# A change to a kernel

A Trainium2 kernel in Tile. Each change is traced through the code before it is run; then its result is given, and at the end why.

## The inputs

From the reference program:

~~~python
D_MODEL = 1024
BATCH = 1
SEQ = 512
DEPTH = 1
DEC_BATCH = 8
DEC_SEQ = 8
PAST_LEN = 1024
PAGE_SIZE = 128
ATTN_GROUPS = ((128, 1), (512, 4), (2048, 16))
N_GROUPS = 3
HEADS_PER_GROUP = 4
ATTN_HEAD_DIM = 128
N_ATTN_HEADS = N_GROUPS * HEADS_PER_GROUP
ATTN_QKV_W = N_ATTN_HEADS * ATTN_HEAD_DIM
ATTN_OUT_W = HEADS_PER_GROUP * ATTN_HEAD_DIM
BAND_BLOCK = 128
HG_EXPAND = 128
HG_HEADS = D_MODEL // HG_EXPAND
HG_DK = HG_EXPAND
HG_DV = D_MODEL // HG_HEADS
HG_W = HG_HEADS * HG_DK
HG_CHUNK = 64
D_FF = 4 * D_MODEL
SPLITS = [ATTN_QKV_W, 2 * ATTN_QKV_W, 3 * ATTN_QKV_W,
          3 * ATTN_QKV_W + HG_W, 3 * ATTN_QKV_W + 2 * HG_W, 3 * ATTN_QKV_W + 3 * HG_W,
          3 * ATTN_QKV_W + 4 * HG_W, 3 * ATTN_QKV_W + 4 * HG_W + D_MODEL]
N_IN = 3 * ATTN_QKV_W + 4 * HG_W + 2 * D_MODEL
DN_ALPHA = (2 * DEPTH) ** 0.25
DN_BETA = (8 * DEPTH) ** -0.25
LN_EPS = 1e-5
RMS_EPS = 1e-6
kernel_name = "hybrid_dilated_attn_hgrn2_decoder_step"
F32 = jnp.float32
~~~

The reference program's inputs, by name, type and shape:

~~~text
x_prompt: float32 [1, 512, 1024]
x_sample: float32 [8, 8, 1024]
c_prompt: float32 [1, 1024]
c_sample: float32 [8, 1024]
cache_kv_w128: float32 [1, 8, 128, 2, 4, 128]
cache_kv_w512: float32 [1, 8, 512, 2, 4, 128]
cache_kv_w2048: float32 [1, 8, 1024, 2, 4, 128]
state_hgrn: float32 [1, 8, 8, 128, 128]
w_ada: float32 [1, 1024, 6144]
b_ada: float32 [1, 6144]
w_in: float32 [1, 1024, 10752]
lb_param: float32 [2, 1024]
hg_norm_w: float32 [1, 128]
w_branch_a: float32 [1, 512, 1024]
w_branch_b: float32 [1, 1024, 1024]
w_out: float32 [1, 1024, 1024]
ln1_g: float32 [1, 1024]
ln1_b: float32 [1, 1024]
w_up: float32 [1, 1024, 4096]
b_up: float32 [1, 4096]
w_down: float32 [1, 4096, 1024]
b_down: float32 [1, 1024]
ln2_g: float32 [1, 1024]
ln2_b: float32 [1, 1024]
~~~

## The kernel

This version passes the check below. Parts that the changes do not touch are left out, as marked.

~~~python
import math
from collections import deque
from contextlib import ExitStack
import numpy as np
import concourse.bass as bass
import concourse.tile as tile
from concourse import mybir
from concourse._compat import with_exitstack
F32 = mybir.dt.float32
F32R = mybir.dt.float32r
U8 = mybir.dt.uint8
AF = mybir.ActivationFunctionType
OP = mybir.AluOpType
AX = mybir.AxisListType
D = 1024
KT = D // 128
NP = 512
NB = 8
NTK = 8
NS = NB * NTK
NT = NP + NS
HF = NT // 2
NH = 4
DIL = (1, 4, 16)
CACHE = (128, 512, 1024)
NEG = -1.0e30
ALPHA = 2.0 ** 0.25
LN_EPS = 1e-5
# ... lines 29 to 39 stand in the diff
TRD = 900
LND = 1200
APART = 6
LNQ = 3200
NPG = 64
AHEAD_K = 8
LN2 = 2500
# ... lines 47 to 53 stand in the diff
    i = np.arange(128)[:, None]
    j = np.arange(128)[None, :]
    c[:, C_ID:C_ID + 128] = np.eye(128, dtype=np.float32)
    st = 128 + i - np.arange(256)[None, :]
    c[:, C_M0:C_M0 + 256] = np.where((st >= 0) & (st <= 128), -st, NEG)
    c[:, C_M1:C_M1 + 128] = np.where(i >= j, -4.0 * (i - j), NEG)
    c[:, C_M2:C_M2 + 128] = np.where((i >= j) & ((i - j) % 4 == 0), -4.0 * (i - j), NEG)
# ... lines 61 to 66 stand in the diff
            if g == 0:
                steps = 128 + t - j[0]
                ok = j[0] >= t
            elif g == 1:
                steps = 128 + t // 4 - j[0]
# ... lines 72 to 75 left out
            c[p, C_SBC + g * 128:C_SBC + (g + 1) * 128] = np.where(
                ok, -sl * (DIL[g] * steps).astype(np.float32), np.float32(NEG))
        for p in range(128):
            h, t, b = p // 32, p // 4 % 8, p % 4
            for e in range(2):
                row = np.full(64, NEG, np.float32)
                for t2 in range(t + 1):
# ... lines 83 to 92 stand in the diff
    for n, h in enumerate(LEVELS):
        if h == 0:
            m[:, n] = i == j
        else:
            m[:, n] = (j // h == i // h + 1) & ((i // h) % 2 == 0)
    return c, m
class Engine:
    done, read, clock = {}, {}, {}
    top = 0.0
# ... lines 102 to 104 left out
    def enter(self, outs, ins, cost, latency=0.0, size=0):
        c = Engine
# ... lines 107 to 123 left out
    def when(cls, t):
        end, _, lat = cls.done.get(t.tensor.name, (0.0, None, 0.0))
        return end + lat
    def __getattr__(self, op):
        f = getattr(self.eng, op)
        def call(out, *args, **kw):
# ... lines 130 to 146 left out
            else:
                end = self.enter(outs, aps, self.fixed + self.rate * out.free_size(), 60.0)
                Engine.top = max(Engine.top, end)
            return f(out, *args, **kw)
        return call
class Side:
    def __init__(self, classes, rho):
        self.cls = [deque(c) for c in classes]
        self.of = {n: i for i, c in enumerate(classes) for n in c}
        self.turn = list(self.of)
        self.lanes = {n: deque() for n in self.of}
        self.ready = {n: 0.0 for n in self.of}
        self.rho = list(rho)
        self.credit = [0.0] * len(classes)
    @property
    def now(self):
        return Engine.clock["PE"]
    def add(self, lane, gen):
        self.lanes[lane].append(gen)
    def busy(self, lanes=None):
        return any(self.lanes[n] for n in (lanes or self.lanes))
    def run(self, n):
        Engine.top = 0.0
        try:
            c, d = next(self.lanes[n][0])
        except StopIteration:
            self.lanes[n].popleft()
# ... lines 174 to 180 stand in the diff
            self.ready[n] = self.now + d
    def pump(self, main):
        for i, cls in enumerate(self.cls):
            self.credit[i] = min(self.credit[i] + main * self.rho[i], 2500.0)
            for _ in range(len(cls)):
                n = cls[0]
                cls.rotate(-1)
                if self.credit[i] > 0 and self.lanes[n] and self.ready[n] <= self.now:
                    self.run(n)
    def drain(self, lanes=None, until=None):
        names = [n for n in self.turn if lanes is None or n in lanes]
        while any(self.lanes[n] for n in names) and not (until and until()):
            self.run(min((n for n in names if self.lanes[n]), key=lambda n: self.ready[n]))
@with_exitstack
def decoder_step(ctx, tc, I, O):
    nc = tc.nc
    consts = ctx.enter_context(tc.tile_pool(name="consts", bufs=1))
    pages = ctx.enter_context(tc.tile_pool(name="pages", bufs=NPG))
    raw = ctx.enter_context(tc.tile_pool(name="raw", bufs=NRAW))
    small = ctx.enter_context(tc.tile_pool(name="small", bufs=2))
    dram = ctx.enter_context(tc.tile_pool(name="dram", bufs=1, space=bass.MemoryType.DRAM))
    psum = ctx.enter_context(tc.tile_pool(name="psum", bufs=2, space=bass.MemoryType.PSUM))
    ctx.enter_context(tc.manual_schedule())
    Engine.done, Engine.read, Engine.clock = {}, {}, {"DMA": 0.0}
    V, A = Engine(nc.vector, "DVE", 65.0, 1.05), Engine(nc.scalar, "ACT", 90.0, 0.84)
    G, PE, SP = Engine(nc.gpsimd, "POOL", 60.0, 1.85), Engine(nc.tensor, "PE", 0.0, 0.0), Engine(nc.sync, "SP", 0.0, 0.0)
    side = Side((("p", "r", "n", "a"), ("s",)), (RHO_P, RHO_S))
    def page(shape, name, dtype=F32):
        return pages.tile(shape, dtype, name=name, tag="page")
    def bank(shape, tag, bufs=2):
        return psum.tile(shape, F32, name=tag, tag=tag, bufs=bufs)
    def tiny(shape, name, bufs=2):
        return small.tile(shape, F32, name=name, tag=name, bufs=bufs)
# ... lines 214 to 216 left out
    ident = consts.tile([128, 128], F32, name="ident")
    SP.dma_start(ident, I["cst"][:, C_ID:C_ID + 128])
    cst = consts.tile([128, C_END - 128], F32, name="cst")
# ... lines 220 to 233 left out
    def unit(src, row0, nk, col0, W, blocks, tok=False):
        units.append(dict(src=src, row0=row0, nk=nk, col0=col0, W=W, blocks=blocks, slots=[], w={}, tok=tok))
# ... lines 236 to 254 left out
        return sum(kk for _, kk, _ in u["slots"]) == u["nk"]
# ... lines 256 to 258 left out
    def split(u, j):
        load_more()
        if not loaded(u):
            side.drain(("a",))
# ... lines 263 to 285 left out
    def split_slot(u, j, s):
        k0, kk, t = u["slots"][s]
        hi, lo = u["w"].setdefault(j, ([], []))
        for k in range(0, kk, 4):
            src = t[:, k:k + 4, j * 128:(j + 1) * 128]
# ... lines 291 to 293 left out
            V.tensor_sub(lo[-1], src, hi[-1])
    def mm_part(w, nk, xs, h, ps, ks):
# ... lines 296 to 298 left out
        for k in ks:
            for m, (ww, xi) in enumerate(seq):
                PE.matmul(ps, ww[k // 4][:, k % 4], xs[xi][k][:, h * HF:(h + 1) * HF],
                          start=(k == 0 and m == 0), stop=(k == nk - 1 and m == 2))
                n += 1
                if n % 8 == 0 and n < 3 * len(ks):
                    side.pump(8 * 123.0)
    def mm_half(w, nk, xs, h, ps):
        mm_part(w, nk, xs, h, ps, range(nk))
    TERMS = ((0, 0), (1, 0), (0, 1))
    def rows_of(c):
        return 128 if c < 4 else NS
    def nothing(k):
        pass
    def mm_tokens(w, xs, toks, ks, before=nothing, cols=slice(0, 512), tag="lin", n=128):
        ps = bank([n, 512], tag)[:, cols]
        for k in ks:
            before(k)
            for m, (xi, wi) in enumerate(TERMS):
                PE.matmul(ps, toks(xs[xi][k]), w[k][wi][:, cols], start=(k == ks[0] and m == 0),
                          stop=(k == ks[-1] and m == 2))
            if k % 2 and k < ks[-1]:
                side.pump(6 * 219.0)
        return ps
# ... lines 323 to 335 stand in the diff
            for k in ks:
                u["w"].pop(k)
            if j > 5:
                blk["after"](u.pop("out"))
    def run_block(u, j):
        blk = u["blocks"][j]
        if u["tok"]:
            return run_tokens(u, j)
        for h in range(2):
            ps = bank([128, HF], "lin")
            mm_half(u["w"][j], u["nk"], blk["x"], h, ps)
            blk["evac"](h, ps)
            side.pump(8 * 123.0)
        u["w"].pop(j)
        if blk.get("after"):
            blk["after"]()
    def hv(t, h):
        return t[:, h * HF:(h + 1) * HF]
    cT = consts.tile([128, KT, 32], F32, name="cT")
    G.memset(cT, 0.0)
    csg = consts.tile([72, 128], F32, name="csg")
    A.activation(csg, ctile, AF.Tanh, scale=0.5)
    V.scalar_tensor_tensor(csg, csg, 1.0, ctile, op0=OP.add, op1=OP.mult)
    V.tensor_scalar(csg, csg, 0.5, None, op0=OP.mult)
    pv = bank([128, 256], "tr")
    PE.transpose(pv[:, 128:200], csg, ident[:72, :72])
    PE.transpose(pv[:, 0:128], vecs, ident)
    V.tensor_copy(cT[:, :, 0:9], pv[:, 128:200].rearrange("p (k n) -> p k n", n=9))
    vT = consts.tile([128, 128], F32, name="vT")
# ... lines 365 to 370 left out
    V.tensor_scalar(hnw, vcol(V_HN, 0), 0.5, None, op0=OP.mult)
# ... lines 372 to 384 left out
        units.append(dict(src=I["w_ada"][0], row0=0, nk=8, col0=s * 512, W=512, blocks=[None], slots=[], w={}, ada=s, tok=False))
    def ada_load(s):
        wk = [page([128, 2, 256], "wada") for _ in range(KT)]
        for k in range(KT):
            src = I["w_ada"][0][k * 128:(k + 1) * 128, 0:2048].rearrange("p (a c) -> p a c", a=2)
            SP.dma_start(wk[k], src[:, :, s * 256:(s + 1) * 256])
        return [w.rearrange("p a c -> p (a c)") for w in wk]
    def ada(s, wk=None, u=None):
# ... lines 393 to 399 left out
        pa = bank([128, 512], "tr")
# ... lines 401 to 408 left out
        pm = bank([128, 4, 128], "tr")
# ... lines 410 to 418 left out
        V.tensor_add(m, mt, b.to_broadcast(list(mt.shape)))
# ... lines 420 to 424 left out
    def msam(part, k):
        return mod[:, part * 8 + k, 1:9][:, :, None].to_broadcast([128, NB, NTK])
    def sm(ap):
        return ap.rearrange("p (b t) -> p b t", t=NTK)
    w_in = I["w_in"][0]
    QKV = 1536
    U_hi, U_lo = [None] * KT, [None] * KT
    u_x = (U_hi, U_lo)
    attn = [None] * NH
    At_hi, At_lo = [None] * NH, [None] * NH
# ... lines 435 to 437 left out
    qs = [consts.tile([128, NH, NS], F32, name=f"qs{g}") for g in range(3)]
    ks = [consts.tile([128, NH, NS], F32, name=f"ks{g}") for g in range(2)]
    vsam = {}
    stat_p = consts.tile([128, 3, 4, 2, NH], F32, name="stat_p")
    osc = [dram.tile([NH, NP, 128], F32, name=f"osc{g}") for g in range(2)]
    ssc = [dram.tile([NP, 8], F32, name=f"ssc{g}") for g in range(2)]
    xsc = dram.tile([KT, 128, NT], F32, name="xsc")
    ssam = dram.tile([3, 2, 128, 4, 128], F32, name="ssam")
# ... lines 446 to 455 stand in the diff
    qt, kt_, vt = {}, {}, {}
    att_done = [0]
    cache_in = [I["cache_kv_w128"], I["cache_kv_w512"], I["cache_kv_w2048"]]
    out_p = [O[2], O[3], O[4]]
    out_s = [O[6], O[7], O[8]]
    kmax = [128, 512, 512]
    cmask = [C_M0, C_M1, C_M2]
    def toks(t, g, c):
        return t[:, NP:NT] if c == 4 else t[:, c * 128:(c + 1) * 128] if g == 0 else t[:, c:NP:4]
# ... lines 465 to 470 left out
    def prompt_att(g, h):
        q, k, vtm = qt.pop((g, h)), kt_.pop((g, h)), vt[g]
        if h == NH - 1:
            vt.pop(g)
        sl = float(SLOPES[g, h])
        Mx = cst[:, cmask[g]:cmask[g] + (256 if g == 0 else 128)]
        kp = bank([128, 4, 128], "tr")
        for c in range(4):
            if g or c == 3:
                PE.transpose(kp[:, c], toks(k, g, c), ident)
        ktm = page([128, 4, 128], "ktm")
        if g:
            V.tensor_copy(ktm, kp)
# ... lines 484 to 487 left out
        nm = stat_p[:, g, :, 0, h]
        ls = stat_p[:, g, :, 1, h]
# ... lines 490 to 525 left out
        for a in range(0, len(pairs), 4):
            n = min(4, len(pairs) - a)
            tp = bank([128, 4, 128], "tr")
# ... lines 529 to 535 left out
        for n, (c, kc, _) in enumerate(pairs):
            first = n == 0 or pairs[n - 1][0] != c
# ... lines 538 to 569 left out
    def prompt_merge():
        st = tiny([128, 3, 2, 16], "stn", 1)
# ... lines 572 to 578 left out
        def load(h):
            og = [O0[h]]
            for g in (1, 2):
                t = page([128, 4, 128], "og")
                SP.dma_start(t, osc[g - 1][h].rearrange("(c i) d -> i c d", i=128))
                og.append(t)
            return og
        nxt = load(0)
        yield 0, tuple(sgs)
        for g in (1, 2):
            for x in range(2):
                V.tensor_copy(st[:, g, x].rearrange("p (h c) -> p h c", c=4),
                              sgs[g - 1][:, :, x * 4:x * 4 + 4].rearrange("p c h -> p h c"))
        w = merge_weights(st, 16)
        for h in range(NH):
            og = nxt
            if h + 1 < NH:
                nxt = load(h + 1)
            yield 0, (w, *og)
            for g in range(3):
                eng = V if g == 0 else G
                eng.tensor_mul(og[g], og[g], w[:, g, h * 4:h * 4 + 4, None].to_broadcast([128, 4, 128]))
# ... lines 601 to 603 left out
            tp = bank([128, 4, 128], "tr")
            for c in range(4):
                PE.transpose(tp[:, c], og[0][:, c], ident)
            A.activation(attn_page(h)[:, 0:NP], tp.rearrange("p a b -> p (a b)"), AF.Copy)
            yield 436, 0
        attn_parts()
    def attn_page(h):
        if attn[h] is None:
            attn[h] = page([128, NT], "attn")
# ... lines 613 to 619 stand in the diff
            exact_parts(attn[h], At_hi, At_lo, h, "at")
            yield 0, 2500
    def kv_rows(g, x, r, ap, new):
        a = ap[:, x].rearrange("r h d -> r (h d)")
        if g == 0:
            return a[0:120] if new else a
# ... lines 626 to 633 stand in the diff
            g, b, r, x = n = kv_order.popleft()
            kv[n] = page([128, 512], "kv")
# ... lines 636 to 642 stand in the diff
        qp = page([128, 2 * NH, 32], "qp")
        for e in range(2):
            V.tensor_copy(qp[:, e * NH:e * NH + NH].rearrange("p h (t b) -> p h b t", b=4),
                          qs[g][:, :, 32 * e:32 * e + 32].rearrange("p h (b t) -> p h b t", t=8))
        vn, kn = vsam.pop(g).rearrange("p h d -> p (h d)"), page([NS, NH * 128], "kns")
        tp = bank([64, NH, 128], "tr")
        for h in range(NH):
            PE.transpose(tp[:, h], ks[g % 2][:, h], ident)
        V.tensor_copy(kn, tp.rearrange("p h d -> p (h d)"))
        for x, t in enumerate((kn, vn)):
            G.dma_start(out_s[g][0, :, base:base + 8, x].rearrange("b t h d -> b t (h d)"), t)
        yield 436, 500
        for e in range(2):
            sp = bank([128, 64], "att")
            for h in range(NH):
                PE.matmul(sp[32 * h:32 * h + 32], qp[:, e * NH + h], ks[g % 2][:, h],
                          start=True, stop=True, skip_group_check=True)
            sb = tiny([128, 64], "sbn")
            on = consts.tile([128, 130], F32, name=f"on{g}{e}")
            o = C_SBN + (2 * g + e) * 64
            V.tensor_add(sb, sp, cst[:, o:o + 64])
            softmax(sb, on[:, 128:129], on[:, 129:130])
            yield 250, None
            tp = bank([64, 128], "tr")
            PE.transpose(tp, sb, ident)
            pn = tiny([64, 128], "pn")
            A.activation(pn, tp, AF.Copy)
            yield 109, None
            op = bank([128, 128], "att")
            for h in range(NH):
                PE.matmul(op[32 * h:32 * h + 32], pn[:, 32 * h:32 * h + 32], vn[:, h * 128:(h + 1) * 128],
                          start=True, stop=True, skip_group_check=True)
# ... lines 675 to 678 left out
        if sam_done[0] == 6:
            side.add("r", sample_merge())
    def softmax(sb, nm, ls):
        V.tensor_reduce(nm, sb, axis=AX.X, op=OP.max)
        V.tensor_scalar(nm, nm, -1.0, None, op0=OP.mult)
        A.activation(sb, sb, AF.Exp, bias=nm, accum_out=ls)
    def pick(dst, src, col, first=None):
        for n in range(4):
            part, m = src[:, n], cst[:, col + n:col + n + 1]
            if n or first is not None:
                V.scalar_tensor_tensor(dst, part, m, dst if n else first, op0=OP.mult, op1=OP.add)
# ... lines 690 to 777 stand in the diff
            m = tiny([128, 2], "mm")
            for n, t in enumerate(parts):
                V.tensor_copy(st[:, 0:2, n], t[:, 128:130])
            V.tensor_reduce(m[:, 0:1], st[:, 0], axis=AX.X, op=OP.min)
            V.tensor_scalar(st[:, 0], st[:, 0], m[:, 0:1], -1.0, op0=OP.subtract, op1=OP.mult)
            A.activation(st[:, 0], st[:, 0], AF.Exp)
            V.tensor_mul(st[:, 2], st[:, 0], st[:, 1])
            V.tensor_reduce(m[:, 1:2], st[:, 2], axis=AX.X, op=OP.add)
            V.reciprocal(m[:, 1:2], m[:, 1:2])
            V.tensor_scalar(st[:, 0], st[:, 0], m[:, 1:2], None, op0=OP.mult)
            o = tiny([128, 128], "omg")
            V.tensor_scalar(o, parts[0][:, 0:128], st[:, 0, 0:1], None, op0=OP.mult)
            for n in range(1, 6):
                V.scalar_tensor_tensor(o, parts[n][:, 0:128], st[:, 0, n:n + 1], o, op0=OP.mult, op1=OP.add)
            yield 0, None
            tp = bank([128, 128], "tr")
            PE.transpose(tp, o, ident)
            for h in range(NH):
                A.activation(attn_page(h)[:, NP + e * 32:NP + e * 32 + 32].rearrange("p (b t) -> p t b", t=8),
                             tp[:, 32 * h:32 * h + 32].rearrange("p (t b) -> p t b", b=4), AF.Copy)
            yield 109, 0
        attn_parts()
    def q_block(g, h):
        t = page([128, NT], "qT")
        qt[g, h] = t
        def evac(hf, ps):
            A.activation(hv(t, hf), ps, AF.Copy, scale=QSCALE)
# ... lines 805 to 810 left out
    def lazy(maker):
        st = {}
# ... lines 813 to 820 left out
    def k_block(g, h):
        if g == 0 and h == 0:
            side.drain(("n",), lambda: (2, 1) in Onew)
# ... lines 824 to 829 left out
        def after():
            side.add("p", prompt_att(g, h))
            if h == NH - 1:
                side.add("n", new_tokens(g))
        return dict(evac=evac, after=after)
    def v_tokens(g):
        def out(c):
            return page([128, NH, 128], "vtm") if c < 4 else page([NS, NH, 128], "vns")
        def done(c, t):
# ... lines 839 to 843 left out
            elif c == 3:
                G.dma_start(dst, t)
        def after(ts):
            vsam[g] = ts.pop()
            vt[g] = ts
        return dict(out=out, done=done, after=after, toks=lambda t, c: toks(t, g, c))
# ... lines 850 to 853 left out
    for g in (2, 1, 0):
        if g == 2:
            unit(w_in, 0, 8, g * 512, 512, [bind(q_block, g, h) for h in range(NH)])
        unit(w_in, 0, 8, 2 * QKV + g * 512, 512, [v_tokens(g)] * 10, tok=True)
        for hh in (0, 2):
            if g < 2:
# ... lines 860 to 866 stand in the diff
    for t in Asam + qrm:
        G.memset(t, 0.0)
    msq = consts.tile([128, 8, 5], F32, name="msq")
    G.memset(msq, 1.0)
    rstd = consts.tile([128, 8, 5], F32, name="rstd")
    oraw = {}
    hg_done = [0]
    def hq_block(h):
        t = page([128, NT], "hq")
        hq[h] = t
# ... lines 877 to 880 left out
    def hf_block(h):
        t = page([128, NT], "hf")
        k = page([128, NT], "hk")
        hf_[h], hk[h] = t, k
# ... lines 885 to 889 left out
        def after():
            if h % 4 > 1:
                side.add("p", hgrn(h))
        return dict(evac=evac, after=after)
    def hi_tokens(h0):
        def out(c):
# ... lines 896 to 901 stand in the diff
    def ho_block(h):
        t = page([128, NT], "hso")
        hso[h] = t
        def evac(hf, ps):
# ... lines 906 to 908 left out
    def s0_load(h):
        t = [page([128, 4, 128], "S0") for _ in range(2)]
        for e in range(2):
            SP.dma_start(t[e], I["state_hgrn"][0, 4 * e:4 * e + 4, h].rearrange("b k v -> k b v"))
        return t
    S0n = {}
    def hgrn(h):
# ... lines 916 to 923 stand in the diff
                Amat.append(page([128, 4, 128], "Amat"))
                V.memset(Amat[-1], 0.0)
        a, asm, qz = Amat[h % 2], Asam[h % 2], qrm[h % 2]
        qr = page([128, NT], "qr")
# ... lines 928 to 931 left out
        n = NT
        for lv in (2, 4, 8):
            Tl[lv] = T[:, off:off + NT // lv]
            off += NT // lv
# ... lines 936 to 944 stand in the diff
            if lv == 64:
                for c in range(4):
                    PE.matmul(ap_[0:64, c, 0:64], k[:, c * 128:c * 128 + 64], qq[:, c * 128 + 64:c * 128 + 128],
                              start=True, stop=True)
            elif lv == 32:
                for c in range(4):
                    for x in (0, 64):
                        i = c * 128 + x
                        PE.matmul(ap_[x:x + 32, c, 0:32], k[:, i:i + 32], qq[:, i + 32:i + 64], start=True, stop=True,
                                  skip_group_check=True)
# ... lines 955 to 958 left out
            if lv <= 4:
                sA = bank([64, 64], "tr")
                PE.matmul(sA, k[:, NP:NT], qq[:, NP:NT], start=True, stop=True)
                cost += 112
            if lv:
                w = NT if lv <= 4 else NP
                qv = qr[:, :w].rearrange("p (a s l) -> p a s l", s=2, l=lv)
                kv = k[:, :w].rearrange("p (a s l) -> p a s l", s=2, l=lv)
                tv = Tl[lv][:, :w // lv].rearrange("p (a s) -> p a s", s=2)
                na = w // (2 * lv)
                V.tensor_mul(qv[:, :, 1], qv[:, :, 1], tv[:, :, 0:1].to_broadcast([128, na, lv]))
                (G if lv in KPOOL else V).tensor_mul(kv[:, :, 0], kv[:, :, 0], tv[:, :, 1:2].to_broadcast([128, na, lv]))
                (G if lv in TPOOL else V).tensor_mul(Tl[2 * lv][:, :na], tv[:, :, 0], tv[:, :, 1])
            if lv == 0:
                V.copy_predicated(a, lm[:, n:n + 1, :].to_broadcast([128, 4, 128]), ap_)
                V.copy_predicated(asm, lm[0:64, n, 0:64], sA)
            elif lv < 32:
# ... lines 976 to 978 left out
                V.copy_predicated(odd(a), odd(lm[:, n:n + 1, :]).to_broadcast([128, 4, na, lv]), odd(ap_))
                if lv <= 4:
                    V.copy_predicated(asm, lm[0:64, n, 0:64], sA)
            elif lv == 32:
# ... lines 983 to 987 left out
        kp = bank([128, 4, 128], "tr")
        for c in range(4):
            PE.transpose(kp[:, c], k[:, c * 128:(c + 1) * 128], ident)
        ktm = page([128, 4, 128], "hktm")
# ... lines 992 to 999 stand in the diff
                "p (b t) -> p b t", t=8)[:, 0:16:5], qr[:, NP + 32 * e:NP + 32 * e + 32].rearrange("p (b t) -> p b t", t=8))
        sp = bank([128, 4, 128], "att")
        for c in range(4):
            PE.matmul(sp[:, c], ktm[:, c], vtm[c], start=True, stop=True)
# ... lines 1004 to 1009 left out
        op = bank([128, 4, 128], "att")
# ... lines 1011 to 1016 left out
        for c in range(4):
            jk = tiny([128, 128], "junk")
# ... lines 1019 to 1021 left out
        PE.matmul(os_, asm, vsm, start=True, stop=False, skip_group_check=True)
        for b in range(4):
            for e in range(2):
                PE.matmul(os_[32 * e:32 * e + 32], qz[:, 4 * e + b], S0[e][:, b], start=False, stop=(b == 3),
                          skip_group_check=True)
        ots = tiny([64, 128], "Ohs", 4)
        V.tensor_copy(ots, os_)
        jk = tiny([128, 128], "junk")
        A.activation(jk[0:64], os_, AF.Square, accum_out=msq[0:64, h, 4:5])
# ... lines 1031 to 1044 stand in the diff
            side.add("r", hgrn_out(h - 1, h))
    def hgrn_out(h0, h1):
        n = h1 - h0 + 1
        A.activation(rstd[:, h0:h1 + 1], msq[:, h0:h1 + 1], AF.Sqrt, bias=epsr, scale=1.0 / 128)
        V.reciprocal(rstd[:, h0:h1 + 1], rstd[:, h0:h1 + 1])
        yield 0, None
        for h in range(h0, h1 + 1):
            ot, ots = oraw.pop(h)
            so = hso.pop(h)
            G.tensor_mul(ot, ot, rstd[:, h, 0:4, None].to_broadcast([128, 4, 128]))
            G.tensor_scalar(ots, ots, rstd[0:64, h, 4:5], None, op0=OP.mult)
            yield 0, None
            tp = bank([128, 4, 128], "tr")
            for c in range(4):
                PE.transpose(tp[:, c], ot[:, c], ident)
# ... lines 1060 to 1062 left out
            V.scalar_tensor_tensor(hg[:, 0:NP], tp.rearrange("p a b -> p (a b)"), nw, so[:, 0:NP], op0=OP.mult, op1=OP.mult)
            yield 436, 0
            tp = bank([128, 64], "tr")
            PE.transpose(tp, ots, ident[0:64, 0:64])
            V.scalar_tensor_tensor(hg[:, NP:NT], tp, nw, so[:, NP:NT], op0=OP.mult, op1=OP.mult)
            yield 109, 0
    ada_after = {(0, 1): 4, (0, 3): 5, (2, 1): 6, (2, 3): 7, (4, 1): 8, (4, 3): 9, (6, 1): 10, (6, 3): 11}
    for hh in (0, 2, 4, 6):
        for n, (f, off) in enumerate(((hq_block, HQ), (hf_block, HFo), (None, HI), (ho_block, HO))):
            if f:
                unit(w_in, 0, 8, off + hh * 128, 256, [bind(f, hh), bind(f, hh + 1)])
            elif hh % 4 == 0:
                unit(w_in, 0, 8, off + hh * 128, 512, [hi_tokens(hh)] * 10, tok=True)
            if n % 2:
                ada_unit(ada_after[hh, n])
# ... lines 1078 to 1083 stand in the diff
            A.activation(hv(t, hf), ps, AF.Tanh, scale=0.5)
        return dict(evac=evac)
    def exact_parts(src, hi, lo, k, nm):
        hi[k] = page([128, NT], nm + "h", F32R)
        lo[k] = page([128, NT], nm + "l", F32R)
        A.activation(hi[k], src, AF.Copy)
        V.tensor_sub(lo[k], src, hi[k])
# ... lines 1091 to 1095 left out
    def bb_block(n):
        ta, tb = sga.pop(n), sgb.pop(n)
        Mg_hi[n], Mg_lo[n] = page([128, NT], "mgh", F32R), page([128, NT], "mgl", F32R)
        def evac(hf, ps):
# ... lines 1100 to 1102 left out
            A.activation(hv(Mg_hi[n], hf), t, AF.Copy)
            V.tensor_sub(hv(Mg_lo[n], hf), t, hv(Mg_hi[n], hf))
        return dict(evac=evac)
    g2m = consts.tile([128, KT, 9], F32, name="g2m")
    gbl = consts.tile([128, 2, KT], F32, name="gbl")
    b2m = consts.tile([128, KT, 9], F32, name="b2m")
    def ln1_gains():
        V.tensor_mul(g2m, mod[:, 32:40], vT[:, V_L1G:V_L1G + KT, None].to_broadcast([128, KT, 9]))
        V.tensor_mul(b2m, mod[:, 32:40], vT[:, V_L1B:V_L1B + KT, None].to_broadcast([128, KT, 9]))
# ... lines 1112 to 1115 left out
    def before_a():
        ln1_gains()
        side.drain(until=lambda: At_hi[NH - 1] is not None)
# ... lines 1119 to 1123 left out
    def before_b():
        A.activation(tiny([128, 1], "pre"), epsa, AF.Sqrt)
        side.drain()
# ... lines 1127 to 1130 left out
    def branch_units(w, nk, f, xs, before, after=None):
# ... lines 1132 to 1156 left out
    def x_load(e):
        ts = []
        for b in range(5):
            rows = 128 if b < 4 else NS
            t = page([128, 512], "xtm")
            src = I["x_prompt"][0, b * 128:(b + 1) * 128] if b < 4 else I["x_sample"].rearrange("b t d -> (b t) d")
# ... lines 1163 to 1165 left out
    def x_transposed(xtm, ks):
        for k in ks:
# ... lines 1168 to 1171 left out
            for b in range(4):
                PE.transpose(xp[:, b], xtm[b][:, c], ident)
            A.activation(t[:, 0:NP], xp.rearrange("p a b -> p (a b)"), AF.Copy)
            xsp = bank([128, NS], "tr")
            PE.transpose(xsp, xtm[4][0:64, c], ident[0:64, 0:64])
            V.tensor_copy(t[:, NP:NT], xsp)
# ... lines 1178 to 1180 left out
    def ahead(i):
        while i < len(flat):
            u, j = flat[i]
            if "ada" in u:
                if id(u) not in done_split:
                    done_split.add(id(u))
                    side.add("a", ada(u["ada"], u=u))
# ... lines 1188 to 1193 left out
    def make_u(k):
        t = page([128, NT], "u32")
        U_hi[k], U_lo[k] = page([128, NT], "uh", F32R), page([128, NT], "ul", F32R)
        x = xT[k]
        A.activation(U_hi[k][:, 0:NP], x[:, 0:NP], AF.Identity, scale=mcol(1, k), bias=mcol(0, k))
        G.tensor_mul(sm(t[:, NP:NT]), sm(x[:, NP:NT]), msam(1, k))
        G.tensor_add(sm(t[:, NP:NT]), sm(t[:, NP:NT]), msam(0, k))
# ... lines 1201 to 1206 stand in the diff
    xb = x_load(1)
    wa.append(ada_load(2))
    load_one()
    wa.append(ada_load(3))
    load_more()
    SP.dma_start(cst, I["cst"][:, 0:C_ID])
    n_early = 3
    u0 = units[0]
    early = {}
    def early_mm(k):
# ... lines 1217 to 1223 stand in the diff
        done_split.add((id(u0), j))
        split_slot(u0, j, 0)
    shift = [ada(s, w) for s, w in enumerate(wa)]
    wa.clear()
# ... lines 1228 to 1245 left out
    early_mm(KT - 1)
    shift.clear()
    for j in range(n_early):
        for h in range(2):
            u0["blocks"][j]["evac"](h, early[j, h])
        u0["w"].pop(j)
# ... lines 1252 to 1257 stand in the diff
        if "ada" in u:
            continue
        ahead(i)
        ahead(i + 1)
        if i == len(flat) - 1:
            split_once(units[n_front], 0)
        side.drain(("p",), lambda: len(side.lanes["p"]) <= BACKLOG)
        blk = u["blocks"][j]
        if blk.get("before"):
            blk["before"]()
        run_block(u, j)
        n_run += 1
        if n_run == 4:
            for e in range(2):
                t = page([128, 4, 128], "lmf")
                SP.dma_start(t, I["lmask"][:, 4 * e:4 * e + 4])
                G.tensor_copy(lm[:, 4 * e:4 * e + 4], t)
    side.drain()
    def blocks_of(us):
        return [(u, j) for u in us for j in range(4)]
    def halves_apart(blocks, xs, evac, apart, between=None, before=None):
# ... lines 1279 to 1282 left out
        for n, h in order:
# ... lines 1284 to 1290 left out
            ps = bank([128, HF], "lin")
            mm_half(u["w"][j], 8, xs, h, ps)
            evac(n, h, ps)
            if h:
                u["w"].pop(j)
            side.pump(8 * 123.0)
    def gated(dst, ps, hf, part, k):
        cols = hf if isinstance(hf, slice) else slice(hf * HF, hf * HF + HF)
        d, n = dst[:, cols], cols.stop - cols.start
        e = min(n, NP - cols.start)
        V.scalar_tensor_tensor(d[:, 0:e], ps[:, 0:e], mcol(part, k), d[:, 0:e], op0=OP.mult, op1=OP.add)
        if e < n:
            t = tiny([128, NS], "gs")
            V.tensor_mul(sm(t), sm(ps[:, e:n]), msam(part, k))
            V.tensor_add(d[:, e:n], d[:, e:n], t)
# ... lines 1306 to 1312 stand in the diff
                          skip_group_check=True)
            t = page([128, HF], "lns")
# ... lines 1315 to 1321 stand in the diff
        t = total(lambda k: hv(hT[k], h))
        yield 1200, 700
        pb = spread_sum(t)
        sq = [page([128, 2, HF], "sq") for _ in range(4)]
        for k in range(KT):
            V.tensor_sub(hv(hT[k], h), hv(hT[k], h), pb)
# ... lines 1328 to 1331 left out
        pb = spread_sum(t)
        rs = page([128, HF], "lnr")
        A.activation(rs, pb, AF.Sqrt, bias=epsa)
        V.reciprocal(rs, rs)
        yield 500, 0
        e = HF if h == 0 else NP - HF
        us = {}
        for i in range(-1, KT + 1):
            k = i + 1
            if k < KT:
                t = hv(hT[k], h)
                u = us[k] = page([128, HF], "u2t")
                if h:
                    G.tensor_mul(u[:, e:HF], t[:, e:HF], rs[:, e:HF])
                    G.tensor_mul(sm(u[:, e:HF]), sm(u[:, e:HF]), g2m[:, k, 1:9, None].to_broadcast([128, NB, NTK]))
# ... lines 1347 to 1362 left out
    side.rho[0] = 0.6
# ... lines 1364 to 1374 left out
    side.drain()
# ... lines 1376 to 1393 left out
        ps = bank([128, HF], "lin")
# ... lines 1395 to 1404 left out
    side.drain()
# ... lines 1406 to 1443 left out
    R = [[None, None] for _ in range(5)]
    def residual():
        for e in range(2):
# ... lines 1447 to 1449 left out
            tp = bank([128, 4, 128], "tr")
# ... lines 1451 to 1455 left out
        for c in range(NM // 128):
            for e in range(2):
                tp = bank([128, 4, 128], "tr")
# ... lines 1459 to 1465 left out
    for i, (u, j, xs, ev) in enumerate(seq):
# ... lines 1467 to 1482 left out
    side.drain()
    U2_hi[:] = U2_lo[:] = [None] * 8
    lgb = [[page([128, 512], "lgb") for _ in range(2)] for _ in range(2)]
    for x, nm in enumerate(("ln2_g", "ln2_b")):
# ... lines 1487 to 1500 left out
    def tokens_major(n):
# ... lines 1502 to 1504 left out
        tp = bank([128, len(cs), 128], "tr")
# ... lines 1506 to 1532 left out
    def normalize(c, last):
# ... lines 1534 to 1536 left out
        parts = ([(0, 256, G), (512, 1024, V), (256, 512, V)] if last else
                 [(0, 512, G), (512, 1024, V)])
        parts = [(R[c][a // 512][:, a % 512:a % 512 + b - a], *(lgb[x][a // 512][0:n, a % 512:a % 512 + b - a] for x in range(2)),
# ... lines 1540 to 1553 left out
    side.rho[0] = 2.0
# ... lines 1555 to 1575 left out
    def tiles(w, e):
        for c in range(NM // 128):
# ... lines 1578 to 1588 left out
            if e:
                if last:
                    side.drain()
# ... lines 1592 to 1605 left out
def laid_out(inputs):
    a = {n: np.ascontiguousarray(inputs[n]) for n in _INS if n not in ROWS and not n.startswith("c_")}
    rows = [np.asarray(inputs[n]).reshape(-1, 128) for n in ROWS]
# ... lines 1609 to 1626 left out
~~~

## The check

Each version is built for the chip and then run in the instruction-level simulator with its race detector on. The run must end, and the outputs must be finite and agree with the reference within bounds. A version can fail by a data race, a semaphore race, a deadlock, NaN or inf, wrong values, a read of memory that it has not written, or a refusal by the build. The simulator fills memory that was never written with NaN and refuses most reads of bytes that still belong to an earlier tile. Tile gives a tile its slot at its first write; tiles of one tag take their slots in the order in which the code first writes them, while other ready work may be reordered; a deadlock over slots is found when the kernel is built. The race detector takes semaphore waits and drains, with what follows from them, as order. Queue order serves between TensorE's matmuls and transposes, except in the row-tile case below; on another engine it does not order a compute instruction's write after an earlier compute instruction's read, whatever the distance. It also counts as data races, when nothing orders them, two engines on one PSUM bank and 32-partition quadrant, reads included; two matmuls from different row tiles of one tiling mode into one bank and quadrant; and two Pool instructions in which different Q7 cores both read or both write the same 16 partitions, the cores being counted from each operand's start partition. A wait on an engine's compute instruction covers its earlier compute instructions. Most reads of SBUF or PSUM bytes last written under another tensor's name are refused, padding included.

## Change 1, to the kernel above

~~~diff
--- before.py
+++ after.py
@@ -29,11 +29,12 @@
 RMS_EPS = 1e-6
 QSCALE = 128.0 ** -0.5
 SLOPES = (2.0 ** (-8.0 * np.arange(1, 13, dtype=np.float32) / 12)).astype(np.float32).reshape(3, 4)
-C_M0, C_M1, C_M2, C_SBC, C_SBN, C_BM, C_HM, C_RM, C_ID = 0, 256, 384, 512, 896, 1280, 1284, 1288, 1296
+C_M0, C_M1, C_M2, C_SBC, C_SBN, C_BM, C_RM, C_ID = 0, 256, 384, 512, 896, 1280, 1284, 1292
 C_END = C_ID + 128
 LEVELS = (0, 1, 2, 4, 8, 16, 32, 64)
-RHO_P, RHO_S = 0.75, 0.22
-LAT = 600.0
+RHO_P, RHO_S = 0.8, 0.35
+LAT = 400.0
+LATN = 800.0
 BACKLOG = 3
 HGD = 1500
 PVN, QKN = 4, 4
@@ -47,7 +48,7 @@
 SPH = 0
 KPOOL, TPOOL = (1, 2, 4, 8, 16, 32, 64), (1, 2, 4, 8, 16, 32, 64)
 NRAW = 3
-KV_AHEAD = 6
+KV_AHEAD = 8
 ROWS = {"b_ada": 0, "b_up": 48, "ln1_g": 80, "ln1_b": 88, "b_down": 96, "lb_param": 104, "hg_norm_w": 120}
 def shape_constants():
     c = np.zeros((128, C_END), np.float32)
@@ -61,6 +62,8 @@
     for g in range(3):
         for p in range(128):
             h, t = divmod(p, 32)
+            if g == 0:
+                t %= NTK
             if t >= NTK:
                 continue
             sl = SLOPES[g, h]
@@ -83,10 +86,8 @@
                     if (t - t2) % DIL[g] == 0:
                         row[(4 * e + b) * 8 + t2] = -SLOPES[g, h] * np.float32(t - t2)
                 c[p, C_SBN + (2 * g + e) * 64:C_SBN + (2 * g + e + 1) * 64] = row
-    for p in range(NS):
+    for p in range(128):
         c[p, C_BM + p // NTK % 4] = 1.0
-    for p in range(128):
-        c[p, C_HM + p // 8 % 4] = 1.0
         c[p, C_RM + p % 4] = 1.0
         c[p, C_RM + 4 + p % 8 // 2] = 1.0
     m = np.zeros((128, 8, 128), np.float32)
@@ -174,7 +175,7 @@
             return
         self.credit[self.of[n]] -= c
         if d is None:
-            self.ready[n] = Engine.top + LAT
+            self.ready[n] = Engine.top + LATN
         elif isinstance(d, tuple):
             self.ready[n] = max(Engine.when(t) for t in d) + LAT
         else:
@@ -323,13 +324,24 @@
     def run_tokens(u, j):
         blk = u["blocks"][j]
         c, ks = j % 5, range(j // 5 * 4, j // 5 * 4 + 4)
-        ps = mm_tokens(u["w"], u_x, lambda t: blk["toks"](t, c), ks, n=rows_of(c))
+        if c == 4:
+            ps = bank([128, 512], "lin")
+            for k in ks:
+                for m in range(2):
+                    PE.matmul(ps, xs[k // 4][:, k % 4], u["w"][k][m], start=(k == ks[0] and m == 0),
+                              stop=(k == ks[-1] and m == 1))
+                if k % 2 and k < ks[-1]:
+                    side.pump(4 * 219.0)
+            parts = [ps[0:NS], ps[NS:128]]
+        else:
+            parts = [mm_tokens(u["w"], u_x, lambda t: blk["toks"](t, c), ks)]
         t = blk["out"](c) if j < 5 else u["out"][c]
         if j < 5:
             u.setdefault("out", []).append(t)
-            A.activation(t, ps.rearrange("p (h d) -> p h d", d=128), AF.Copy)
-        else:
-            V.tensor_add(t, t, ps.rearrange("p (h d) -> p h d", d=128))
+            A.activation(t, parts.pop().rearrange("p (h d) -> p h d", d=128), AF.Copy)
+        for p in parts:
+            V.tensor_add(t, t, p.rearrange("p (h d) -> p h d", d=128))
+        if j >= 5:
             blk["done"](c, t)
         side.pump(6 * 219.0)
         if c == 4:
@@ -446,10 +458,8 @@
     ssst = dram.tile([3, 2, 128, 4, 2], F32, name="ssst")
     sst = consts.tile([128, 3, 2, 4, 2], F32, name="sst")
     qm = consts.tile([128, NH, 32], F32, name="qm")
-    pm0 = consts.tile([128, NH, 32], F32, name="pm0")
-    pm = consts.tile([128, NH, 8], F32, name="pm")
-    for t in (qm, pm0):
-        G.memset(t, 0.0)
+    pm = consts.tile([128, 4, NH, 8], F32, name="pm")
+    G.memset(qm, 0.0)
     Onew = {}
     O0 = [None] * NH
     merged = [0]
@@ -613,7 +623,7 @@
         return attn[h]
     def attn_parts():
         merged[0] += 1
-        if merged[0] == 2:
+        if merged[0] == 3:
             side.add("r", attn_split())
     def attn_split():
         for h in range(NH):
@@ -626,8 +636,8 @@
         if g == 1:
             return a.rearrange("(i r) e -> i r e", r=4)[0:126 if new else 128, r]
         return a[0:1024].rearrange("(m s) e -> m s e", s=16)[:, 2 * r:2 * r + 2]
-    kv_order = deque((g, b, r, x) for g in (2, 1, 0) for b in range(NB) for x in range(2)
-                     for r in range(4 if g else 1))
+    kv_order = deque([(g, b, r, x) for g in (2, 1) for b in range(NB) for x in range(2) for r in range(4)]
+                     + [(0, 4 * e + n, 0, x) for e in range(2) for x in range(2) for n in range(4)])
     kv = {}
     def kv_more():
         while kv_order and len(kv) < KV_AHEAD:
@@ -636,7 +646,7 @@
             SP.dma_start(kv[n], kv_rows(g, x, r, cache_in[g][0, b], False))
     def kv_store(g, b, r, x):
         skip = 128 - (120, 126, 128)[g]
-        SP.dma_start(kv_rows(g, x, r, out_s[g][0, b], True), kv[g, b, r, x][skip:128])
+        SP.dma_start(kv_rows(g, x, r, out_s[g][0, b], True), kv.pop((g, b, r, x))[skip:128])
     sam_done = [0]
     def new_tokens(g):
         base = CACHE[g] - (8 if g < 2 else 0)
@@ -690,88 +700,85 @@
             else:
                 V.tensor_scalar(dst, part, m, None, op0=OP.mult)
     def sample_att(g):
-        nr = 1 if g == 0 else 4
         bias = cst[:, C_SBC + g * 128:C_SBC + (g + 1) * 128]
-        p = pm if g else pm0
         kv_more()
         yield 0, 0
-        for b in range(NB):
-            V.tensor_copy(qm[:, :, 0:8], qs[g][:, :, b * 8:b * 8 + 8])
-            yield 0, tuple(kv[g, b, r, 0] for r in range(nr))
+        for c in range(NB if g else 2):
+            e, b = (c // 4, c % 4) if g else (c, 0)
+            tiles = [(g, c, r) if g else (g, 4 * c + r, 0) for r in range(4)]
+            if g:
+                V.tensor_copy(qm[:, :, 0:8], qs[g][:, :, c * 8:c * 8 + 8])
+            q = qm if g else qs[g][:, :, 32 * c:32 * c + 32]
+            yield 0, tuple(kv[t + (0,)] for t in tiles)
             kts = []
             for h in range(NH):
-                tp = bank([128, nr, 128], "st", 1)
-                for r in range(nr):
-                    PE.transpose(tp[:, r], kv[g, b, r, 0][:, h * 128:(h + 1) * 128], ident)
-                kts.append(page([128, nr, 128], "KT"))
+                tp = bank([128, 4, 128], "sx")
+                for n, t in enumerate(tiles):
+                    PE.transpose(tp[:, n], kv[t + (0,)][:, h * 128:(h + 1) * 128], ident)
+                kts.append(page([128, 4, 128], "KT"))
                 if h % 2:
                     V.tensor_copy(kts[h], tp)
                 else:
                     A.activation(kts[h], tp, AF.Copy)
-                if g or h == NH - 1:
-                    yield 109 * (nr if g else NH), (kts[h],)
-            for r in range(nr):
-                kv_store(g, b, r, 0)
-                kv.pop((g, b, r, 0))
+                yield 436, (kts[h if h == NH - 1 else max(h - 1, 0)],)
+            for t in tiles:
+                kv_store(*t, 0)
             kv_more()
-            ss = bank([128, nr, 128], "ss", 1)
+            ss = bank([128, 4, 128], "sx")
             for h in range(NH):
-                PE.matmul(ss[32 * h:32 * h + 32], qm[:, h], kts[h], start=True, stop=True, skip_group_check=True)
+                PE.matmul(ss[32 * h:32 * h + 32], q[:, h], kts[h], start=True, stop=True, skip_group_check=True)
             sb = tiny([128, 128], "sb")
-            nm, ls = (sst[:, g, b // 4, b % 4, x:x + 1] for x in range(2))
+            pick(sb, ss, C_RM + 4 * (g - 1) if g else C_BM, bias)
+            softmax(sb, *(sst[:, g, e, b, x:x + 1] for x in range(2)))
+            yield 937, None
+            tp = bank([128, 128], "sx")
+            PE.transpose(tp, sb, ident)
             if g:
-                pick(sb, ss, C_RM + 4 * (g - 1), bias)
+                V.tensor_copy(pm[:, 0], tp.rearrange("p (h t) -> p h t", t=32)[:, :, 0:8])
             else:
-                V.tensor_add(sb, ss[:, 0], bias)
-            softmax(sb, nm, ls)
-            yield 235 * nr, None
-            tp = bank([128, 128], "st", 1)
-            PE.transpose(tp, sb, ident)
-            V.tensor_copy(p[:, :, 0:8], tp.rearrange("p (h t) -> p h t", t=32)[:, :, 0:8])
+                V.tensor_copy(pm, tp.rearrange("p (h n t) -> p n h t", n=4, t=8))
             yield 109, None
-            op = bank([128, nr, 128], "ss", 1)
-            for x in range(4):
-                if g:
-                    PE.matmul(op[32 * x:32 * x + 32], p.rearrange("p h t -> p (h t)"),
-                              kv[g, b, x, 1].rearrange("p (h d) -> p h d", d=128), start=True, stop=True, skip_group_check=True)
-                else:
-                    PE.matmul(op[32 * x:32 * x + 32, 0], p[:, x], kv[g, b, 0, 1][:, x * 128:(x + 1) * 128],
-                              start=True, stop=True, skip_group_check=True)
-            for r in range(nr):
-                kv_store(g, b, r, 1)
-                kv.pop((g, b, r, 1))
+            op = bank([128, 4, 128], "sx")
+            for n, t in enumerate(tiles):
+                PE.matmul(op[32 * n:32 * n + 32], pm[:, 0 if g else n].rearrange("p h t -> p (h t)"),
+                          kv[t + (1,)].rearrange("p (h d) -> p h d", d=128), start=True, stop=True, skip_group_check=True)
+            for t in tiles:
+                kv_store(*t, 1)
             kv_more()
             od = tiny([128, 128], "od")
-            if g:
-                pick(od, op, C_HM)
-            else:
-                V.tensor_copy(od, op[:, 0])
-            G.dma_start(ssam[g, b // 4, :, b % 4], od)
-            yield 235 * nr, 0
+            pick(od, op, C_BM)
+            G.dma_start(ssam[g, e, :, b], od)
+            yield 937, 0
         for e in range(2):
-            G.dma_start(ssst[g, e], sst[:, g, e])
+            n = 4 if g else 1
+            G.dma_start(ssst[g, e, :, 0:n], sst[:, g, e, 0:n])
         sam_done[0] += 1
         if sam_done[0] == 6:
             side.add("r", sample_merge())
     def sample_rows(g, e):
-        s = ssam[g, e]
-        if g == 0:
-            return [(32 * h, s.rearrange("(h x) b d -> h (x b) d", x=32)[h, 0:32]) for h in range(NH)]
-        row = 4 * 128
-        def rows(first, step, n):
-            return bass.AP(tensor=s.tensor, offset=s.offset + first * row, ap=[[step * row, 4], [128, n], [1, 128]])
-        if g == 1:
-            return [(32 * h + 16 * u, rows(8 * h + 4 * u, 33, 4)) for h in range(NH) for u in range(2)]
-        return [(32 * h, rows(8 * h, 34, 8)) for h in range(NH)]
+        s, t, row = ssam[g, e], ssst[g, e], 4 * 128
+        def rows(first, *dims):
+            return bass.AP(tensor=s.tensor, offset=s.offset + first * row, ap=[list(d) for d in dims] + [[1, 128]])
+        out = []
+        for h in range(NH):
+            if g == 0:
+                out.append((32 * h, 0, rows(8 * h, (row, 8), (32 * row, 4))))
+                out.append((32 * h, 128, bass.AP(tensor=t.tensor, offset=t.offset + 32 * h * 8, ap=[[8, 8], [64, 4], [1, 2]])))
+            elif g == 1:
+                out += [(32 * h + 16 * u, 0, rows(8 * h + 4 * u, (33 * row, 4), (128, 4))) for u in range(2)]
+            else:
+                out.append((32 * h, 0, rows(8 * h, (34 * row, 4), (128, 8))))
+        if g:
+            out.append((0, 128, t.rearrange("(h x) b d -> h (x b) d", x=32)[:, 0:32]))
+        return out
     def sample_merge():
         for e in range(2):
             parts = []
             for g in range(3):
                 t = tiny([128, 130], "om", 3)
-                for p0, rows in sample_rows(g, e):
-                    n = 16 if g == 1 else 32
-                    SP.dma_start(t[p0:p0 + n, 0:128], rows)
-                SP.dma_start(t[:, 128:130], ssst[g, e].rearrange("(h x) b d -> h (x b) d", x=32)[:, 0:32])
+                for p0, col, src in sample_rows(g, e):
+                    n = int(np.prod(src.shape[:-1]))
+                    SP.dma_start(t[p0:p0 + n, col:col + src.shape[-1]], src)
                 parts += [t, Onew[g, e]]
             yield 0, tuple(parts)
             st = tiny([128, 3, 6], "ms")
@@ -860,7 +867,7 @@
                 pair(q_block, 0, g, hh)
             pair(k_block, QKV, g, hh)
     HQ, HFo, HI, HO = 4608, 5632, 6656, 7680
-    hq, hf_, hk, hvv, hso = {}, {}, {}, {}, {}
+    hq, hf_, hk, hvv, hvp, hso = {}, {}, {}, {}, {}, {}
     Amat = []
     Asam = [consts.tile([64, 64], F32, name=f"Asam{i}") for i in range(2)]
     qrm = [consts.tile([128, NB, 32], F32, name=f"qrm{i}") for i in range(2)]
@@ -896,6 +903,14 @@
             return page([128, 4, 128], "hvtm") if c < 4 else page([NS, 4, 128], "hvs")
         def after(ts):
             hvv[h0] = ts
+            vs = ts[4]
+            for e in range(2):
+                t = page([96, 4, 128], "hvp", F32R)
+                hvp[h0, e] = t
+                own, other = slice(32 * e, 32 * e + 32), slice(32 - 32 * e, 64 - 32 * e)
+                A.activation(t[own], vs[own], AF.Copy)
+                V.tensor_sub(t[64:96], vs[own], t[own])
+                A.activation(t[other], vs[own], AF.Copy)
             for h in (h0, h0 + 1):
                 side.add("p", hgrn(h))
         return dict(out=out, done=lambda c, t: None, after=after, toks=lambda t, c: toks(t, 0, c))
@@ -916,8 +931,11 @@
         q, f, k = hq.pop(h), hf_.pop(h), hk.pop(h)
         vtm = [t[:, h % 4] for t in hvv[h - h % 4]]
         vsm = vtm.pop()
+        vparts = [hvp[h - h % 4, e][:, h % 4] for e in range(2)]
         if h % 4 == 3:
             hvv.pop(h - 3)
+            for e in range(2):
+                hvp.pop((h - 3, e))
         S0 = s0_load(h)
         if not Amat:
             for _ in range(2):
@@ -936,9 +954,6 @@
         for lv in (16, 32, 64, 128):
             Tl[lv] = T[:, off:off + NP // lv]
             off += NP // lv
-        vm = page([64, 4, 128], "vm")
-        G.tensor_mul(vm, vsm[:, None, :].to_broadcast([64, 4, 128]),
-                     cst[0:64, C_BM:C_BM + 4, None].to_broadcast([64, 4, 128]))
         for n, lv in enumerate(LEVELS):
             qq = q if lv == 0 else qr
             ap_ = bank([128, 4, 128], "att")
@@ -992,8 +1007,17 @@
         A.activation(ktm, kp, AF.Copy)
         kp = bank([64, 128], "tr")
         PE.transpose(kp, k[:, NP:NT], ident)
-        ksm = tiny([64, 128], "ksm")
-        A.activation(ksm, kp, AF.Copy)
+        ksm = small.tile([96, 2, 128], F32R, name="ksm", tag="ksm", bufs=2)
+        for e in range(2):
+            own, other = slice(32 * e, 32 * e + 32), slice(32 - 32 * e, 64 - 32 * e)
+            A.activation(ksm[own, e], kp[own], AF.Copy)
+            V.tensor_sub(ksm[other, e], kp[own], ksm[own, e])
+            A.activation(ksm[64:96, e], kp[own], AF.Copy)
+        vm = []
+        for e in range(2):
+            vm.append(page([96, 4, 128], "vm", F32R))
+            G.tensor_mul(vm[e], vparts[e][:, None, :].to_broadcast([96, 4, 128]),
+                         cst[0:96, C_BM:C_BM + 4, None].to_broadcast([96, 4, 128]))
         yield 545, None
         for e in range(2):
             V.tensor_copy(qz[:, 4 * e:4 * e + 4].rearrange("p b t -> p (b t)")[:, 0:3 * 40 + 8].rearrange(
@@ -1031,14 +1055,13 @@
         yield 213 + 8 * 110, 0
         for e in range(2):
             np_ = bank([128, 4, 128], "att")
-            r_ = slice(32 * e, 32 * e + 32)
-            PE.matmul(np_, ksm[r_], vm[r_].rearrange("p b v -> p (b v)"), start=True, stop=True)
+            PE.matmul(np_, ksm[:, e], vm[e].rearrange("p b v -> p (b v)"), start=True, stop=True)
             t8 = Tl[8][:, 64 + 4 * e:64 + 4 * e + 4]
             G.tensor_mul(S0[e], S0[e], t8[:, :, None].to_broadcast([128, 4, 128]))
             ns = page([128, 4, 128], "nS")
             V.tensor_add(ns, S0[e], np_)
             G.dma_start(O[9][0, 4 * e:4 * e + 4, h].rearrange("b k v -> k b v"), ns)
-            yield 858, 0
+            yield 216, 0
         oraw[h] = (ot, ots)
         hg_done[0] += 1
         if hg_done[0] % 2 == 0:
@@ -1078,6 +1101,8 @@
     GA, GB = 8704, 9728
     sga, sgb, mra = {}, {}, {}
     def gate_block(n, d, nm):
+        if (n, nm) == (0, "gb"):
+            attn_parts()
         t = page([128, NT], nm)
         d[n] = t
         def evac(hf, ps):
@@ -1201,6 +1226,7 @@
         V.tensor_scalar(t[:, 0:NP], x[:, 0:NP], mcol(1, k), mcol(0, k), op0=OP.mult, op1=OP.add)
         A.activation(U_hi[k][:, NP:NT], t[:, NP:NT], AF.Copy)
         V.tensor_sub(U_lo[k], t, U_hi[k])
+    xs = [page([128, 4, 128], "xs", F32R) for _ in range(2)]
     xa = x_load(0)
     load_one()
     wa = [ada_load(0), ada_load(1)]
@@ -1217,7 +1243,7 @@
         for j in range(n_early):
             for h in range(2):
                 if k == 0:
-                    early[j, h] = bank([128, HF], *(("lin", 2), ("att", 2), ("ss" if h else "st", 1))[j])
+                    early[j, h] = bank([128, HF], ("lin", "att", "sx")[j])
                 mm_part(u0["w"][j], 8, u_x, h, early[j, h], (k,))
     x_transposed(xa, range(4))
     for j in range(n_early):
@@ -1252,6 +1278,8 @@
     kv_more()
     for k in range(KT):
         SP.dma_start(xsc[k], xT[k])
+        for e, t in enumerate((U_hi[k], U_lo[k])):
+            G.tensor_copy(xs[k // 4][:, k % 4, e * NS:e * NS + NS], t[:, NP:NT])
     for i, (u, j) in enumerate(flat):
         if i < n_early:
             continue
@@ -1306,7 +1334,7 @@
     rstds = []
     def layer_norm_1(h):
         def total(src):
-            pa = bank([128, HF], "ss", 1)
+            pa = bank([128, HF], "sx")
             for k in range(KT):
                 q = k % 4
                 PE.matmul(pa[32 * q:32 * q + 32], ones_s, src(k), start=(k < 4), stop=(k >= 4),
@@ -1315,7 +1343,7 @@
             A.activation(t, pa, AF.Copy)
             return t
         def spread_sum(t):
-            pb = bank([128, HF], "st", 1)
+            pb = bank([128, HF], "sx")
             PE.matmul(pb, comb, t, start=True, stop=True)
             return pb
         yield 0, 700
~~~

### Trace

1. Hunks in order.
- Constants: `C_HM` goes; `C_RM`=1284, `C_ID`=1292; `C_BM` is filled on 128 rows; g=0 bias rows use `t %= NTK`.
- `RHO`, `LAT`, `LATN`, `KV_AHEAD`=8: issue timing, two more "kv" pages.
- `run_tokens`, c==4: a [128,512] "lin" bank from stationary `xs`, split into `ps[0:NS]`, `ps[NS:128]`.
- `pm0` goes; `pm` becomes [128,4,NH,8], no memset.
- `attn_parts` fires at 3; the third call sits in `gate_block` (0,"gb").
- `kv_order` regrouped for g=0; the pop moves into `kv_store`.
- `sample_att`: tags "st"/"ss" become "sx" (bufs 2); g=0 handles 4 batches per trip.
- `sample_rows`/`sample_merge`: new DRAM patterns on `ssam`, `ssst`.
- `hi_tokens.after`: F32R pages `hvp` [96,4,128].
- `hgrn`: F32R `ksm` [96,2,128], F32R `vm[e]`, matmul with K=96.
- `xs`: two F32R pages filled by `G.tensor_copy`.
- `early`, `layer_norm_1`: tag "sx".

2. PSUM space. Before: lin 2, att 2, tr 2, ss 1, st 1 = 8 banks. After: lin 2, att 2, tr 2, sx 2 = 8. The largest "sx" tile is [128,4,128] fp32 = 2048 B, one bank. `early[2,0]` and `early[2,1]` take both slots and are evacuated before `sample_att`. In `layer_norm_1`: `pa` (slot 0, copied out), `pb` (slot 1, live during the subtractions), second `pa` reuses slot 0. Each tile's readers come before the first write of the tile that reuses its slot, so no slot cycle shows for one generator. The space fits.

3. `run_tokens`, c==4. `xs[k//4][:, k%4]` holds hi tokens in columns 0:64, lo in 64:128. m=0,1 give rows 0:64 = xhi·(whi+wlo), rows 64:128 = xlo·(whi+wlo). j=4: `parts.pop()` gives `ps[64:128]`, copied by ACT into `t` (partitions 0:64); DVE then adds `ps[0:64]`. Do ACT and DVE meet in the bank? ACT reads quadrants 2,3, DVE reads 0,1, and the add reads `t`, which waits on ACT. j=9: both adds are on DVE with one PSUM input each, so only one SBUF input exists. Is `xs` written first? The copies run before the `flat` loop, and units[0] is a q unit handled by `early`. The name `xs` resolves to the enclosing pages; `run_tokens` has no local of that name. Closed by the `G.tensor_copy` loop over k=0..7, e=0,1.

4. `sample_att` kv keys. g=0, c=0: tiles (0,0..3,0); order holds e=0: x=0 n=0..3, x=1 n=0..3, eight entries = `KV_AHEAD`. After the K pops, `kv_more` loads e=1 keys; V of c=0 is resident. c=1 mirrors it. For g=2,1 each batch has 8 entries, as before. Keys exist when read.

5. g=0 values. `ss` rows 32h+8n+t; `C_BM` row p selects `p//8%4` = n, and the bias uses t%8. `pm[:, n]` is (h,t) for batch n; `op` rows are 32n+8h+t with column block h', and `C_BM` picks h'=h. All four `pm[:, n]` are written before the g=0 read; g>0 reads only `pm[:, 0]`. `ssam[0,e,:,0]` read: first=8h, step row ×8 (t), 32·row ×4 (n): row 32n+8h+t at slot 0, landing at 32h+4t+n, the (t,b) order of `on`. Stats: `ssst` row stride 8; offset 32h·8, t step 8, n step 64: row 32h+8n+t, slot 0, the only slot written (`0:n` with n=1). No unwritten byte is read.

6. g>0 stats. `t.rearrange("(h x) b d -> h (x b) d", x=32)[:, 0:32]` has shape [4,32,2]; n = 128, width 2, col 128: the old transfer. Data sources give n=32 or 16. Shapes agree.

7. `hvp`, e=0: own=0:32, other=32:64. `V.tensor_sub(t[64:96], vs[0:32], t[0:32])`: both SBUF inputs start at 0. e=1: own=32:64, both start at 32. The start-partition refusal that the Trainium skill, "VectorE: DVE Perf Modes", gives for `tensor_tensor` does not apply. Rows are hi, hi, lo; `ksm` rows are hi, lo, hi for e=0 and lo, hi, hi for e=1; the K=96 sum is khi·vhi+klo·vhi+khi·vlo. Mask rows 64:96 give (p//8)%4 = 0..3, matching token index within the 32. All 96 rows are written.

8. `ksm` writes out of `kp` = `bank([64,128],"tr")`, one bank, quadrants 0 and 1. Per trip:
- e=0: A1 `A.activation(ksm[0:32,0], kp[0:32])`; V1 `V.tensor_sub(ksm[32:64,0], kp[0:32], ksm[0:32,0])`; A2 `A.activation(ksm[64:96,0], kp[0:32])`.
- e=1: A3, V2, A4 on `kp[32:64]`.
V1 waits on A1 through `ksm[0:32,0]`. A2 and V1 both read quadrant 0 of the same bank, on ACT and DVE. Their outputs are disjoint partitions of `ksm`, so no data dependence joins them. The Trainium skill, "PSUM — Partial Sum Buffer", states that two engines on one bank and quadrant collide, read against read included. What orders them? Tile tracks overlap per bank inside a tensor and serialises any same-bank pair of two engines within one tile; `kp` is one tile, so A2 gets a wait on V1, and V2/A4 likewise. The printed passing code has `V.tensor_copy(ots, os_)` beside `A.activation(jk[0:64], os_, ...)`, which depends on that same tracker. The pair is ordered by Tile's bank dependence.

9. Pool instructions. `G.tensor_copy` into `xs`: input and output start at 0, 128 partitions, so each core keeps its own 16. `G.tensor_mul(vm[e], vparts[e], cst[0:96,...])`: all three operands start at 0, 96 partitions. Neighbours on Pool: `G.tensor_scalar(ots, ...)` at 0, the KPOOL/TPOOL multiplies at 0, `G.tensor_mul(S0[e], ...)` at 0. Core-to-partition maps agree throughout. Both new Pool operations read and write F32R; whether Pool may write float32r the Trainium skill does not say, and all printed F32R writers so far are ACT and DVE. This stays an open build risk, not a shown fault.

10. Row tiles. The `np_` matmul now starts at row 0 with K=96 for both e, each into its own "att" tile. The `ss` and `op` matmuls are column tiles from row 0. The output `np_` [128,4,128] is 512 columns. No row-tile pair shares a bank.

11. `attn_parts` count: `prompt_merge`, `sample_merge`, `gate_block(0,"gb")` give 3, and `before_a` drains until `At_hi[3]` is set. Whether the gb maker runs before `before_a` is in left-out lines. `U_hi` pages stay referenced by later units.

12. Page slots. New live pages: `xs` 2 (until the last token unit), kv +2, `hvp` 2 per group, `vm` 2 instead of 1 but allocated later; `attn_split` is delayed until U's last users. The total against `NPG = 64` cannot be formed from the printed lines; a slot deadlock at build is possible. SBUF growth is small: `pm` 512 B against 640 B before, `ksm` 2048 B against 1024 B.

13. Weighing. No printed line shows a certain fault. Possible ones, in order met: a refusal of Pool's F32R output (step 9), a page-slot deadlock under the changed timing (step 12), a collision on `kp` (step 8). The riskiest new access is the ACT/DVE read of `kp[own]`, closed by Tile's same-bank serialisation on the single tile `kp = bank([64, 128], "tr")`, with V1 also bound by its read of `ksm[own, e]`. The forecast is a pass with moderate confidence.

Verdict before the run: it passes the check (chance of passing: 57 in 100).

### Result

The version passed the check.

## Why change 1 passed

A near version read memory that it had not written, or went out of bounds:

~~~text
RuntimeError: Attempt to read data for sbuf tensor sst_132 (id: 28) accessed memory that's partially uninitialized
~~~

From that version to this one:

~~~diff
--- before.py
+++ after.py
@@ -751,5 +751,6 @@
             yield 937, 0
         for e in range(2):
-            G.dma_start(ssst[g, e], sst[:, g, e])
+            n = 4 if g else 1
+            G.dma_start(ssst[g, e, :, 0:n], sst[:, g, e, 0:n])
         sam_done[0] += 1
         if sam_done[0] == 6:
~~~

The weakest place is the statistics tile `sst`, [128, 3, 2, 4, 2]. No printed line clears it; among the printed lines only `softmax` writes it, at `sst[:, g, e, b, x:x + 1]`. Before the change, g=0 ran `for b in range(NB)` with index `b // 4, b % 4`. That filled all four slots of each e, which protected the full copy `G.dma_start(ssst[g, e], sst[:, g, e])`.

After the change g=0 makes two trips with `(c, 0)`, so only slot 0 is written: 2 of 8 floats per partition for each e. The line `n = 4 if g else 1`, with `0:n` on both sides of the DMA, limits the copy to that slot. For g=1 and g=2, eight trips still fill all four slots. The g=0 pattern `[[8, 8], [64, 4], [1, 2]]` then reads only slot 0 of `ssst`, row 32h+8n+t.

The near version kept the full copy. Its message names `sst_132` as partially uninitialized but gives no instruction. The two versions differ only in that DMA, and only at g=0, so the refused read is the g=0 copy, reaching slots 1 to 3. The deciding rule comes from the message: a DMA's read of an SBUF tile must cover only written bytes, even if nothing uses them later. On a chip those slots would likely be copied and never read (not run).

The trace in hindsight. Step 5 decided it: slot 0 is "the only slot written". Step 13 nevertheless ranked `kp` as riskiest and left `sst` out.

Step 3's "a q unit handled by `early`" is false: `n_early = 3` covers three of its four blocks, and the fourth runs in the `flat` loop. It is not a token unit, so nothing follows.

Step 11 rested on left-out lines, step 9 left Pool's F32R output open, and step 12 had no total. The pass settles these for the build and simulator: the output was accepted, no slot deadlock arose, and no race was reported on `kp` (step 8). The chip is not run.

To carry over. When a change regroups a loop so that one case writes fewer slots of a tile that is never cleared, recount the written slots per case. Check every whole-slice copy of that tile against them, even where the extra bytes are never used.
